# A change to a kernel

A Trainium2 kernel in raw Bass. Each change is traced through the code before it is run; then its result is given, and at the end why.

## The inputs

From the reference program:

~~~python
D_MODEL = 1024
BATCH = 1
SEQ = 512
DEPTH = 1
D_POOL = D_MODEL // 2
POOL_WINDOWS = (2, 4, 8, 16)
POOL_GROUP = D_POOL // len(POOL_WINDOWS)
D_GLA_V = D_MODEL // 2
GLA_HEADS = 4
GLA_DK = (D_GLA_V // 2) // GLA_HEADS
GLA_DV = D_GLA_V // GLA_HEADS
GLA_RANK = 16
GATE_NORM = 16.0
GLA_CHUNK = 64
D_IN = D_POOL + 2 * GLA_HEADS * GLA_DK + 2 * D_GLA_V + 2 * GLA_RANK
N_EXPERTS = 32
N_GROUPS = 4
EXPERTS_PER_GROUP = N_EXPERTS // N_GROUPS
TOP_K = 2
D_FF = 512
MOE_BLOCK = 512
EPS = 1e-6
kernel_name = "hybrid_pool_gla_groupmoe_adaln_encoder"
_drawn_inputs = setup_inputs
def setup_inputs(seed: int = 0) -> dict:
    key = jax.random.key(seed)
    ks = jax.random.split(key, 20)
    f32 = jnp.float32
    nrm = lambda k, shape, scale: jax.random.normal(k, shape, f32) * scale
    L, D = DEPTH, D_MODEL
    return {
        "x": nrm(ks[0], (BATCH, SEQ, D), 1.0),
        "c": nrm(ks[1], (BATCH, D), 1.0),
        "w_mod": nrm(ks[2], (L, D, 6 * D), 0.5 * D ** -0.5),
        "b_mod": nrm(ks[3], (L, 6 * D), 0.02),
        "w_in": nrm(ks[4], (L, D, D_IN), D ** -0.5),
        "w_pool": nrm(ks[5], (L, len(POOL_WINDOWS), POOL_GROUP, POOL_GROUP), POOL_GROUP ** -0.5),
        "pool_scale": 1.0 + nrm(ks[6], (L, D_POOL), 0.02),
        "w_gk_up": nrm(ks[7], (L, 2, GLA_RANK, GLA_HEADS * GLA_DK), GLA_RANK ** -0.5),
        "b_gk": nrm(ks[8], (L, 2, GLA_HEADS * GLA_DK), 0.1),
        "gla_norm_g": 1.0 + nrm(ks[9], (L, GLA_DV), 0.02),
        "w_out": nrm(ks[10], (L, D, D), D ** -0.5),
        "w_router": nrm(ks[11], (D, N_EXPERTS), D ** -0.5),
        "b_router": nrm(ks[12], (N_EXPERTS,), 0.01),
        "w1": nrm(ks[13], (L, N_EXPERTS, D, D_FF), D ** -0.5),
        "w3": nrm(ks[14], (L, N_EXPERTS, D, D_FF), D ** -0.5),
        "w2": nrm(ks[15], (L, N_EXPERTS, D_FF, D), D_FF ** -0.5),
        "final_g": 1.0 + nrm(ks[16], (D,), 0.02),
    }
def setup_inputs(seed=0):
    import zlib
    import numpy as np
    out = dict(_drawn_inputs(seed))
    spreads = {}
    factors = {'pool_scale': 5.452, 'b_gk': 4.255, 'gla_norm_g': 4.331, 'final_g': 2.869}
    for name, (base, spread) in spreads.items():
        noise = np.random.default_rng([zlib.crc32(name.encode()), seed]).standard_normal(out[name].shape)
        drawn = base * np.exp(spread * noise) if base else spread * noise
        out[name] = __import__('jax').numpy.asarray(drawn.astype(out[name].dtype))
    for name, factor in factors.items():
        out[name] = (out[name] * factor).astype(out[name].dtype)
    return out
~~~

## The kernel

This version passes the check below. Parts that the changes do not touch are left out, as marked.

~~~python
from contextlib import ExitStack
import numpy as np
import concourse.bass as bass
from concourse import mybir
F32 = mybir.dt.float32
F32R = mybir.dt.float32r
BF16 = mybir.dt.bfloat16
I32 = mybir.dt.int32
ALU = mybir.AluOpType
ACT = mybir.ActivationFunctionType
AX_X = mybir.AxisListType.X
P = 128
D = 1024
S = 512
KD = D // P
# ... lines 16 to 23 left out
E_N, G_N, EPG = 32, 4, 8
DFF = 512
KF = DFF // P
EPS = 1e-6
CAP = 64
PAIRS = E_N // 2
ROUNDS = S // CAP
UNIT = 4096
RING = 8
SLOTS = 9
# ... lines 34 to 37 left out
XTRA = S * 2 // CAP
HALVES_FIRST = (0, 2, 4, 6, 1, 3, 5, 7)
AHEAD = 2
BUFS = 4
# ... lines 42 to 57 left out
def constants():
# ... lines 59 to 61 left out
    cp[:, 128:192] = 1 + np.arange(CAP)[None]
    cp[:, 192:200] = -CAP * np.arange(ROUNDS)[None]
# ... lines 64 to 97 left out
STREAM = dict(m0=0, m2=1, u=2, m1=3, m3=0, qk=1, m4=MIDDLE, v=3, g=0, m5=2, m6=1, m7=3, wo0=2, wo1=1, m8=3, m9=0,
              m10=3, m11=0)
SUMMED = ["m4", "m5", "m6", "m7", "m10", "m11"]
# ... lines 101 to 103 left out
SPLIT = ["u", "qk", "v", "g", "wo0", "wo1"]
# ... lines 105 to 118 left out
PRE_USES = [list(STREAM.values()).count(i) for i in range(SLOTS)]
def build(nc, A, out, g2_row, x1_row):
    ctx = ExitStack()
    with ctx:
        def sb(name, shape, dt=F32):
            return ctx.enter_context(nc.sbuf_tensor(name, shape, dt))
        def sem(name):
            return ctx.enter_context(nc.semaphore(name))
        first = (nc.sbuf_base + 63) // 64 * 64
        total = RING * UNIT + 4 * UNIT + 3 * D + 976
        def place(name, at, shape, dt=F32):
# ... lines 130 to 133 left out
            return nc.alloc_sbuf_tensor_at(name, shape, dt, offset=first + 4 * at)
        assert first + 4 * total <= nc.sbuf_usable_end
        X1, BIG, MID, LOW = (RING * UNIT + i * UNIT for i in range(4))
        YA = RING * UNIT + 4 * UNIT
# ... lines 138 to 156 left out
        y_hi = place("y_hi", YA, [P, D], F32R)
        y_raw = place("y_raw", YA + D, [P, D])
        y_lo = place("y_lo", YA + D, [P, D], F32R)
# ... lines 160 to 170 left out
        slot_tok = place("slot_tok", BIG + D, [P, BUFS, S], F32R)
# ... lines 172 to 191 left out
        w_slot = take(BUFS + 1)
        row_of = take(BUFS + 1).bitcast(I32)
# ... lines 194 to 262 left out
        hid_t = low[:, 3584:4096].rearrange("p (k s) -> p k s", k=KF)
        bank = [ctx.enter_context(nc.psum_tensor(f"bank{i}", [P, 512], F32)) for i in range(8)]
        def sems(names):
            return [sem(n) for n in names.split()]
        landed = [sem(f"landed{i}") for i in range(SLOTS)]
        x_in = [sem(f"x_in{t}") for t in range(NT)]
        cols_in, ident_in, keep_in, tmp_in, small_in, wr_in, bias_rows_in, bias_in, g2bias_in, mod_summed, consts_kept = sems(
            "cols_in ident_in keep_in tmp_in small_in wr_in bias_rows_in bias_in g2bias_in mod_summed consts_kept")
        job_done, out_scalar, out_vector = sems("job_done out_scalar out_vector")
        vector_chain, pool_chain = sems("vector_chain pool_chain")
        cs_ready, cb_ready, ssq_ready, std_ready, xn_ready = sems("cs_ready cb_ready ssq_ready std_ready xn_ready")
        h_mixed, h_parts, wr_parts, w_hi_ready, w_lo_ready, chunk_used = sems("h_mixed h_parts wr_parts w_hi_ready w_lo_ready chunk_used")
        cat_hi_ready, cat_lo_ready, h2_saved = sems("cat_hi_ready cat_lo_ready h2_saved")
        pads_zero, pooled, neg_abs, gate_exp, softplus, b_ready = sems("pads_zero pooled neg_abs gate_exp softplus b_ready")
        exp_ready, qe_ready, kd_ready, att_zero = sems("exp_ready qe_ready kd_ready att_zero")
        ss_done, ss_root, rst_ready, cat_ready, mix_scaled, h2_scaled, h2_ready, lgt_done, lgt_out, chosen = sems(
            "ss_done ss_root rst_ready cat_ready mix_scaled h2_scaled h2_ready lgt_done lgt_out chosen")
        g2_zero, rows_zero, moe_init = sems("g2_zero rows_zero moe_init")
        ident_rounded = sem("ident_rounded")
        rank_cols, p_ready, gath, turned, xg_ready, pt_psum, pt_ready, w_ready = sems(
            "rank_cols onehot_ready gathered turned xg_ready pt_psum pt_ready w_ready")
        a_done, sil_ready, hid_ready, t_done, hidt_ready = sems(
            "up_done sil_ready hid_ready hid_transposed hidt_ready")
        y_done, yf_ready, yh_ready, yl_ready, c_done, acc_done = sems(
            "down_done yf_ready yh_ready yl_ready combined acc_done")
        listed, x_weights, x_rank, x_hot, x_slots, x_cols, x_pt, x_gath, x_turn, x_xg, x_up, x_sil, x_hid = sems(
            "extra_listed extra_weights extra_rank extra_hot extra_slots extra_cols extra_slots_ready extra_gathered extra_turned extra_xg extra_up extra_silu extra_hid")
        x_t, x_ht, x_down, x_yf, x_yh, x_yl, x_c, x_added, x_end, lists_chain = sems(
            "extra_transposed extra_hidt extra_down extra_yf extra_yh extra_yl extra_combined extra_added extra_end lists_chain")
        fin_table, tail_in, fin_ssq, fin_std, fin_rec, fin, stored = sems(
            "fin_table tail_in fin_ssq fin_std fin_rec fin stored")
        block = ctx.enter_context(nc.Block())
        w_mod, w_in, w_out = A["w_mod"][0], A["w_in"][0], A["w_out"][0]
        def rows(w):
            return w.rearrange("(k p) n -> p k n", p=P)
        def unit(slot, k):
            if slot == MIDDLE:
                return mid.rearrange("p (k n) -> p k n", k=k)
            return ring[:, slot, :].rearrange("p (k n) -> p k n", k=k)
        def pre_source(name):
            if name[0] == "m":
                i = int(name[1:])
                return rows(w_mod)[:, :, i * 512:(i + 1) * 512]
            if name[:2] == "wo":
                i = int(name[2:])
                return rows(w_out)[:, :, i * 512:(i + 1) * 512]
            i = dict(u=0, qk=1, v=2, g=3)[name]
            return rows(w_in)[:, :, i * 512:(i + 1) * 512]
        UNITS, XUNIT = [], []
        for p_ in range(PAIRS):
            UNITS += [(p_, k_) for k_ in range(UPP)]
            if p_ == XPAIR:
                XUNIT = list(range(len(UNITS), len(UNITS) + XUNITS))
                UNITS += [(None, k_) for k_ in range(XUNITS)]
        FIRST = [UNITS.index((p_, 0)) for p_ in range(PAIRS)]
        tail_slot = UNITS.index((PAIRS - 2, 4)) % SLOTS
        assert all(n_ % SLOTS != tail_slot for n_ in range(FIRST[PAIRS - 1], len(UNITS)))
        tail_fg = ring[:, tail_slot, 0:D]
# ... lines 321 to 329 stand in the diff
        def read_out(eng, name):
            if name in OUT_SCALAR:
                eng.wait_ge(out_scalar, OUT_SCALAR.index(name) + 1)
            else:
                eng.wait_ge(out_vector, OUT_VECTOR.index(name) + 1)
        def count_of_blocks(eng):
            return eng.value_load(extra_n[0:1, 0:1], min_val=0, max_val=XTRA)
        def further_rounds(eng, go_on, begin=None):
            blocks = count_of_blocks(eng)
            with eng.If(blocks > 0):
                go_on(0)
                with eng.If(blocks > 1):
                    with eng.Fori(1, XTRA) as j:
                        with eng.If(blocks > j):
                            if begin is not None:
                                begin(j)
                            go_on(j)
        def used_up(eng, name):
            if name[:2] == "wo":
                eng.wait_ge(job_done, JOB[f"{name}3"] + 1)
            elif name in SUMMED:
                eng.wait_ge(mod_summed, KD * (SUMMED.index(name) + 1))
            elif name in SPLIT:
                count = KD * (SPLIT.index(name) + 1)
                eng.wait_ge(w_hi_ready, count)
                eng.wait_ge(w_lo_ready, count)
            else:
                eng.wait_ge(job_done, JOB["mr" + name[1:]] + 1)
        @block.sync
        def _(sp):
            x_r = A["x"][0].rearrange("(t p) n -> p t n", p=P)
            sp.dma_start(cols, A["cols"]).then_inc(cols_in, 16)
            for t in range(NT):
                sp.dma_start(x1[:, t, :], x_r[:, t, :]).then_inc(x_in[t], 16)
            for name, slot in STREAM.items():
                if arrival(name) > 1:
                    used_up(sp, [n for n in NAMES if STREAM[n] == slot][arrival(name) - 2])
# ... lines 367 to 378 stand in the diff
                elif n == 6:
                    sp.wait_ge(job_done, JOB["o3"] + 1)
                    sp.wait_ge(ss_done, 1)
                elif n == 7:
                    sp.wait_ge(job_done, JOB["mb11"] + 1)
                    sp.wait_ge(consts_kept, 1)
                elif n == PRE_SLOTS:
                    sp.wait_ge(job_done, JOB["wo13"] + 1)
                elif n == MIDDLE:
                    sp.wait_ge(job_done, JOB["hT31"] + 1)
                    sp.wait_ge(h2_saved, 16 * NT)
                    sp.wait_ge(gath, 16)
                expert_unit(n)
            sp.wait_ge(moe_init, 1)
            sp.wait_ge(listed, 1)
            blocks_ahead = sp.value_load(extra_n[0:1, 1:2], min_val=AHEAD, max_val=XTRA + AHEAD)
            def slot_used_up(n):
                p, k = UNITS[n]
                if p is None:
                    sp.wait_ge(x_down if k == 2 else x_up, blocks_ahead)
                elif k < 4:
                    sp.wait_ge(a_done, 2 * p + (1 + k // 2))
                else:
                    sp.wait_ge(y_done, 2 * p + 2)
            def extra_units(j):
                e = sp.value_load(extra_e[0:1, bass.ds(j, 1)], min_val=0, max_val=E_N - 1)
                if not isinstance(j, int):
                    sp.wait_ge(x_down, j + AHEAD)
# ... lines 407 to 418 stand in the diff
            for t in range(NT):
                sp.wait_ge(fin, t + 1)
                sp.dma_start(out_r[:, t, :], acc[:, t, :]).then_inc(stored, 16)
            sp.wait_ge(stored, 16 * NT)
        def h2_tile(eng, t):
            eng.wait_ge(h2_ready, t + 1)
        def partial_bank(t):
            return bank[JOB[f"hT{t // 2}{t % 2}"] % 8]
        @block.tensor
        def _(pe):
            mm = nc.tensor.matmul
            todo = iter(JOBS)
            def start(name):
                assert next(todo) == name, name
                j = JOB[name]
                if j >= 8:
                    read_out(pe, JOBS[j - 8])
                return bank[j % 8]
            def slot_in(name, k=KD):
                slot = STREAM[name]
                pe.wait_ge(landed[slot], 16 * arrival(name))
                return unit(slot, k)
            def mod_rows(i, b=None):
                if b is None:
                    b = start(f"mr{i}")
                w = slot_in(f"m{i}")
                for k in range(KD):
                    j = k % 4
                    last = mm(b[32 * j:32 * j + 32, :], cb[:, k, :], w[:, k, :], start=k < 4, stop=k >= 4,
                              tile_position=(0, 32 * j), skip_group_check=True)
                last.then_inc(job_done, 1)
            def mod_columns(b, i):
                read_out(pe, f"mr{i}")
                for j in range(4 * i, 4 * i + 4):
                    last = mm(b[:, j:j + 1], modr[:, j * P:(j + 1) * P], quarter, start=True, stop=True)
# ... lines 454 to 484 left out
            def three(out_, hi, lo, w_h, w_l, k, stop, stationary_w):
                for n, (x_, y_) in enumerate(((hi, w_h), (hi, w_l), (lo, w_h))):
                    lhs, rhs = (y_, x_) if stationary_w else (x_, y_)
                    last = mm(out_, lhs, rhs, start=k == 0 and n == 0, stop=stop and n == 2)
# ... lines 489 to 495 left out
            def product(unit_name, names, a_hi, a_lo, stationary_w, ready=None):
                banks = []
                for k in range(KD):
# ... lines 499 to 501 left out
                    if ready is not None:
                        ready(k)
                    for i in range(4):
                        if k == 0:
                            banks.append(start(names[i]))
                        b = banks[i]
                        s_ = slice(i * P, (i + 1) * P)
# ... lines 509 to 526 left out
            for i in range(4):
                b = start(f"gk{i}")
                mm(b[:, :], wup[:, i // 2, (i % 2) * P:(i % 2 + 1) * P], r_t, start=True, stop=True).then_inc(job_done, 1)
            product("v", [f"v{i}" for i in range(4)], h_hi, h_lo, False)
            for g in range(4):
# ... lines 532 to 534 left out
                mm(b[:, :], wpool[:, g, :], up[:, o + left:o + left + S], start=True, stop=True).then_inc(job_done, 1)
            product("g", [f"g{i}" for i in range(4)], h_hi, h_lo, True)
            for d in range(2):
                for pr in range(2):
                    b = start(f"kdt{d}{pr}")
                    pe.wait_ge(kd_ready, 2 * d + pr + 1)
                    for t in range(NT):
                        c = slice(t * P, (t + 1) * P)
                        last = nc.tensor.transpose(b[:, c], kd[:, d, pr, c], ident)
                    last.then_inc(job_done, 1)
            for d in range(2):
                for pr in range(2):
                    b = [start(f"att{d}{2 * pr + hh}") for hh in range(2)]
                    pe.wait_ge(qe_ready, 2 * d + pr + 1)
                    for t in range(NT):
                        c = slice(t * P, (t + 1) * P)
                        for hh in range(2):
                            r = slice(hh * DK, (hh + 1) * DK)
                            last = mm(b[hh][:, c], ke[r, d, pr, c], qe[r, d, pr, c], start=True, stop=True)
# ... lines 554 to 556 left out
            def updates(d, pr):
                read_out(pe, f"kdt{d}{pr}")
                b = [start(f"upd{d}{pr}{par}") for par in range(2)]
                for t in range(NT):
                    for hh in range(2):
                        for par in range(2):
                            r = slice(par * CHUNK, (par + 1) * CHUNK)
                            h = 2 * pr + hh
                            last = mm(b[par][hh * DK:(hh + 1) * DK, t * P:(t + 1) * P],
# ... lines 566 to 569 left out
            def summed_rows(i):
# ... lines 571 to 573 left out
                mm(b[:, :], ones, mod_sum[n], start=True, stop=True).then_inc(job_done, 1)
            def outputs(pr):
# ... lines 576 to 578 left out
                for t in range(NT):
                    for hh in range(2):
                        h = 2 * pr + hh
                        mm(b[hh][:, t * P:(t + 1) * P], v_s[:, t, h * DV:(h + 1) * DV], att[:, h, t * P:(t + 1) * P],
# ... lines 583 to 589 left out
                    for n, (d, ch, si) in enumerate(parts):
                        c = slice(ch * CHUNK, (ch + 1) * CHUNK)
                        for hh in range(2):
                            r = slice(hh * DK, (hh + 1) * DK)
                            last = mm(b[hh][:, c], st[d][r, pr, si, :], qe[r, d, pr, c], start=False, stop=n == len(parts) - 1)
# ... lines 595 to 607 left out
            for i in (8, 9):
                b = start(f"mb{i}")
                read_out(pe, f"mr{i}")
                mm(b[:, :], sel, mrow[:, i - 8, :], start=True, stop=True).then_inc(job_done, 1)
            squares = bank[JOB["rb3"] % 8]
            def sums_of_squares():
                for h in range(HEADS):
                    read_out(pe, f"o{h}")
                    last = mm(squares[32 * h:32 * h + 32, :], ones[:, 0:32], sq[:, h, :], start=True, stop=True,
                              tile_position=(0, 32 * h), skip_group_check=True)
                last.then_inc(ss_done, 1)
            def norms_spread():
                pe.wait_ge(rst_ready, 1)
                for h in range(HEADS):
                    b = norm_banks[h]
                    r_ = slice(32 * h, 32 * h + 32)
                    mm(b[:, :], sel[r_, :], rst[r_, :], start=True, stop=True, tile_position=(32 * h, 0)).then_inc(job_done, 1)
# ... lines 625 to 635 left out
            def second_half(t):
                b = start(f"wo1{t}")
                s_ = slice(t * P, (t + 1) * P)
# ... lines 639 to 648 left out
            def router(t):
                read_out(pe, f"hT{t}1")
                for k in range(KD):
                    j = k % 4
                    last = mm(partial_bank(t)[32 * j:32 * j + 32, 0:P], wrt[:, k, :], h2t[:, k, t * P:(t + 1) * P],
                              start=k < 4, stop=k >= 4, tile_position=(0, 32 * j), skip_group_check=True)
                last.then_inc(lgt_done, 1)
            def logits(t):
                pe.wait_ge(lgt_out, max(t, 1) + 1)
                return mm(lg[:, t * E_N:(t + 1) * E_N], logits_t[:, t * P:(t + 1) * P], fold_r, start=True, stop=True)
# ... lines 659 to 682 left out
            h2_transposed(2)
            router(1)
            unread(6, wo13_bank)
            pe.wait_ge(lgt_out, 1)
            h2_transposed(3)
            router(2)
            start("lg")
            logits(0)
            logits(1)
            router(3)
            logits(2)
            logits(3).then_inc(job_done, 1)
            unread(62, wo13_bank)
            b = start("rk")
            pe.wait_ge(chosen, 1)
            for t in range(NT):
                for u in range(t + 1):
                    last = mm(b[:, t * E_N:(t + 1) * E_N], lower_b if u == t else ones_b, chosen_b[:, u, :],
                              start=u == 0, stop=u == t)
            last.then_inc(job_done, 1)
            b = start("cnt")
            for u in range(NT):
                last = mm(b[:, 0:E_N], ones_b, chosen_b[:, u, :], start=u == 0, stop=u == NT - 1)
            last.then_inc(job_done, 1)
            pe.wait_ge(out_vector, len(OUT_VECTOR))
            pe.wait_ge(out_scalar, len(OUT_SCALAR))
# ... lines 709 to 714 stand in the diff
                by_k = rows_[:, :].rearrange("s (p k) -> s k p", k=KD)
                for k in range(KD):
                    g = (G0, G1)[k // 4]
                    last = nc.tensor.transpose(g[:, (k % 4) * P:(k % 4 + 1) * P], by_k[:, k, :], ident)
                    if k % 4 == 3:
                        last.then_inc(done, 1)
            def turn_hid():
                by_k = hid.rearrange("s (p k) -> s k p", k=KF)
                for k in range(KF):
                    last = nc.tensor.transpose(TB[:, k * P:(k + 1) * P], by_k[:, k, :], ident)
                return last
            def slots_to_partitions():
                for e in range(2):
                    for t in range(NT):
                        mm(A1[e * CAP:(e + 1) * CAP, 0:5], onehot[:, t, e * CAP:(e + 1) * CAP],
                           pair_cols[:, t, e, :], start=t == 0, stop=t == NT - 1)
# ... lines 731 to 739 stand in the diff
                                  unit(n % SLOTS, KD)[:, k, :], start=k == 0, stop=k == KD - 1)
                return last
            def down_half(n0, hf):
                bk = (Y0, Y1)[hf]
                for k in range(KF):
                    for e in range(2):
                        n = n0 + 4 + e
                        last = mm(bk[e * CAP:(e + 1) * CAP, :], hid_t[:, k, e * CAP:(e + 1) * CAP],
# ... lines 748 to 753 stand in the diff
                mm(bk[:, :], slot_tok[:, buf, t * P:(t + 1) * P], hi[:, c], start=True, stop=False)
                return mm(bk[:, :], slot_tok[:, buf, t * P:(t + 1) * P], lo[:, c], start=False, stop=True)
            def extra_up_product(xb):
                for k in range(KD):
                    for at_, w in ((0, 1), (1, 0)):
                        c = slice(at_ * CAP, (at_ + 1) * CAP)
                        last = mm(A1[c, :], xb[:, k, c], unit(XUNIT[w] % SLOTS, KD)[:, k, :], start=k == 0, stop=k == KD - 1)
                return last
            def extra_down_product():
                for k in range(KF):
                    for hf in range(2):
                        last = mm(Y0[hf * CAP:(hf + 1) * CAP, :], hid_t[:, k, 0:CAP],
                                  unit(XUNIT[2] % SLOTS, KF)[:, k, hf * 512:(hf + 1) * 512],
                                  start=k == 0, stop=k == KF - 1)
                return last
            def extra_combine_group(g, bk):
                t, hf = g // 2, g % 2
                r = slice(hf * CAP, (hf + 1) * CAP)
                mm(bk[:, :], extra_slots[r, t * P:(t + 1) * P], extra_y_hi[r, :], start=True, stop=False)
                return mm(bk[:, :], extra_slots[r, t * P:(t + 1) * P], extra_y_lo[r, :], start=False, stop=True)
            def turn(q):
                pe.wait_ge(gath, 16 * q + 16)
                turn_rows(xg_rows, turned)
            pe.wait_ge(moe_init, 1)
            pe.wait_ge(ident_rounded, 1)
            unread(7, Y0)
            pe.wait_ge(p_ready, 1)
            slots_to_partitions().then_inc(pt_psum, 1)
            unread(5, Y0)
            pe.wait_ge(p_ready, 2)
            pe.wait_ge(pt_ready, 1)
            pe.wait_ge(w_ready, 1)
            slots_to_partitions().then_inc(pt_psum, 1)
            unread(42, Y0)
            turn(0)
            def extra_begin(j):
                pe.wait_ge(pt_ready, XPAIR + 2)
                pe.wait_ge(w_ready, XPAIR + 2)
                pe.wait_ge(x_hot, j + 1)
                slots_to_partitions().then_inc(x_slots, 1)
            def pair(p):
                n0 = FIRST[p]
                before = p > 0
# ... lines 797 to 802 stand in the diff
                def combine(groups):
# ... lines 804 to 810 stand in the diff
                    pe.wait_ge(x_cols, 1)
                    pe.wait_ge(x_pt, 1)
                if before:
                    pe.wait_ge(sil_ready, p)
                weights(0)
                up_product(n0, xg[:, p % 2], 0).then_inc(a_done, 1)
                if p == XPAIR + 1:
                    pe.wait_ge(x_end, pe.value_load(extra_n[0:1, 1:2], min_val=AHEAD, max_val=XTRA + AHEAD))
                if before:
                    pe.wait_ge(yl_ready, 2 * p)
                    pe.wait_ge(pt_ready, p + 1 + min(to_come, 1))
                    pe.wait_ge(hidt_ready, p)
                    combine(range(4))
                    pe.wait_ge(hid_ready, p)
                weights(1)
                up_product(n0, xg[:, p % 2], 1).then_inc(a_done, 1)
                if before:
                    combine(range(4, 8))
                    pe.wait_ge(acc_done, 8 * p - 8 + 5)
                pe.wait_ge(hid_ready, p + 1)
                turn_hid().then_inc(t_done, 1)
                if nxt > 1:
                    pe.wait_ge(p_ready, p + 3)
                    if before:
                        pe.wait_ge(acc_done, 8 * p - 8 + 6)
                    else:
                        pe.wait_ge(pt_ready, 2)
                    pe.wait_ge(sil_ready, p + 1)
                    slots_to_partitions().then_inc(pt_psum, 1)
                if nxt > 0:
                    turn(p + 1)
# ... lines 842 to 850 stand in the diff
                p = XPAIR
                xb = xg[:, p % 2]
                pe.wait_ge(xg_ready, 2 * p + 4)
                pe.wait_ge(x_gath, 16 * j + 16)
                turn_rows(xg_rows, x_turn)
                pe.wait_ge(x_cols, j + 1)
                pe.wait_ge(x_xg, 2 * j + 2)
                pe.wait_ge(x_weights, 48 * j + 48)
                extra_up_product(xb).then_inc(x_up, 1)
                pe.wait_ge(x_hid, j + 1)
                turn_hid().then_inc(x_t, 1)
                pe.wait_ge(x_ht, j + 1)
                pe.wait_ge(yl_ready, 2 * p + 2)
                extra_down_product().then_inc(x_down, 1)
                pe.wait_ge(x_yl, j + 1)
                pe.wait_ge(x_pt, j + 1)
                for i, g in enumerate(HALVES_FIRST):
                    extra_combine_group(g, BLOCK_BANKS[i]).then_inc(x_c, 1)
                pe.wait_ge(x_added, 8 * j + 2)
                if not isinstance(j, int):
                    pe.wait_ge(x_added, 8 * j + 8)
            pe.wait_ge(listed, 1)
            for p in range(PAIRS):
                pair(p)
                if p == XPAIR:
# ... lines 876 to 881 stand in the diff
                combine_group(g, (PAIRS - 1) % BUFS, y_hi, y_lo, EXTRA_BANKS[i]).then_inc(c_done, 1)
        def part_free(eng, c):
            if c >= DEPTH:
                u, k = divmod(c - DEPTH, KD)
                if k < KD - 1:
                    eng.wait_ge(chunk_used, (KD - 1) * u + k + 1)
                else:
                    eng.wait_ge(job_done, JOB[LAST_JOB[u]] + 1)
        def wo_part_free(eng, c):
            hf, k = divmod(c - 4 * KD, KD)
            if hf == 0:
                eng.wait_ge(job_done, JOB["g3"] + 1)
            elif k < KD - 1:
                eng.wait_ge(chunk_used, (KD - 1) * 4 + k + 1)
            else:
                eng.wait_ge(job_done, JOB["wo03"] + 1)
        def raw_chunk(c):
            slot = STREAM[SPLIT[c // KD]]
            return unit(slot, KD)[:, c % KD, :]
        @block.scalar
        def _(act):
            a = nc.scalar.activation
            act.dma_start(cp, A["const_keep"]).then_inc(ident_in, 16)
            act.wait_ge(cols_in, 16)
            a(cs, col["c"], ACT.Silu).then_inc(cs_ready, 1)
            for t in range(NT):
                act.wait_ge(x_in[t], 16)
# ... lines 909 to 914 left out
            def high_parts(c0, c1):
                for c in range(c0, c1):
                    name = SPLIT[c // KD]
                    if c % KD == 0 or c == c0:
                        act.wait_ge(landed[STREAM[name]], 16 * arrival(name))
# ... lines 920 to 1039 left out
            def partial_sums(t):
                act.wait_ge(lgt_done, t + 1)
                c = slice(t * P, (t + 1) * P)
# ... lines 1043 to 1066 left out
            A1, A3, TB, Y0, Y1, G0, G1, CA = bank
            slots_bank = CA[:, :].bitcast(BF16)[:, 0:S]
            def take_turned(buf, hf):
                return nc.scalar.copy(xg[:, buf, 4 * hf:4 * hf + 4, :].rearrange("p k s -> p (k s)"), (G0, G1)[hf][:, :])
# ... lines 1071 to 1084 left out
            def pair(p):
                to_come = PAIRS - 1 - p
# ... lines 1087 to 1091 left out
                nc.scalar.copy(hid_t.rearrange("p k s -> p (k s)"), TB[:, :]).then_inc(hidt_ready, 1)
                if to_come > 1:
                    take_slots(p + 2, (p + 2) % BUFS)
                if to_come > 0:
# ... lines 1096 to 1098 left out
                for hf in range(2):
                    c = slice(hf * 512, (hf + 1) * 512)
                    act.wait_ge(yf_ready, 2 * p + 1 + hf)
                    nc.scalar.copy(y_hi[:, c], y_raw[:, c]).then_inc(yh_ready, 1)
            def extra_go_on(j):
# ... lines 1104 to 1107 left out
                a(sil[0:CAP, :], A1[CAP:2 * CAP, :], ACT.Silu).then_inc(x_sil, 1)
                act.wait_ge(x_t, j + 1)
                nc.scalar.copy(hid_t.rearrange("p k s -> p (k s)"), TB[:, :]).then_inc(x_ht, 1)
# ... lines 1111 to 1113 left out
            for p in range(PAIRS):
# ... lines 1115 to 1119 left out
            for t in range(NT):
                act.wait_ge(acc_done, 8 * (PAIRS - 1) + HALVES_FIRST.index(2 * t + 1) + 1)
# ... lines 1122 to 1125 left out
        def _(dve):
# ... lines 1127 to 1143 left out
            def mod_cols(half):
                b = full(dve, f"mcol{half}")
                sh, sc = slice(4 * half, 4 * half + 4), slice(8 + 4 * half, 12 + 4 * half)
# ... lines 1147 to 1178 left out
            def mod_steps(n0, n1):
                for n in range(n0, n1):
                    i, k = divmod(n, KD)
                    slot = STREAM[SUMMED[i]]
                    if k == 0:
                        dve.wait_ge(landed[slot], 16 * arrival(SUMMED[i]))
# ... lines 1185 to 1190 left out
                    v.scalar_tensor_tensor(mod_sum[i], unit(slot, KD)[:, k, :], cs[:, k:k + 1], mod_sum[i],
# ... lines 1192 to 1229 left out
            def mod_row(i):
                b = full(dve, f"mb{i}")
                c = slice((i % 2) * 512, (i % 2 + 1) * 512)
                dst = (g1b, sh2b, sc2b, g2b)[(i - 4) // 2]
                if dst is sc2b:
# ... lines 1235 to 1296 left out
            def residual(hf, t):
                b = full(dve, f"wo{hf}{t}")
                c = slice(hf * 512, (hf + 1) * 512)
# ... lines 1300 to 1341 left out
            def first_of(onehot_out, values, target, n, iota_n, taken=None):
                link(v.tensor_tensor(onehot_out, values, target.unsqueeze(2).to_broadcast([P, NT, n]), ALU.is_equal))
                link(v.scalar_tensor_tensor(onehot_out, onehot_out, -100.0, iota_n, ALU.mult, ALU.add))
                if taken is not None:
                    link(v.scalar_tensor_tensor(onehot_out, taken, 1000.0, onehot_out, ALU.mult, ALU.add))
                link(v.tensor_reduce(rt_m, onehot_out, AX_X, ALU.min))
                link(v.tensor_tensor(onehot_out, onehot_out, rt_m.unsqueeze(2).to_broadcast([P, NT, n]), ALU.is_equal))
            link(v.tensor_reduce(rt_top, rt_gs, AX_X, ALU.max))
            first_of(rt_goh, rt_gs, rt_top, G_N, iota_g)
            goh4 = rt_goh.unsqueeze(3).to_broadcast(big4)
            link(v.tensor_tensor(gview(rt_tmp), gview(rt_sel), goh4, ALU.mult))
            link(v.tensor_reduce(rt_in, gview(rt_tmp).rearrange("p t g e -> p t e g"), AX_X, ALU.add))
            link(v.tensor_tensor(rt_srt, rt_srt, goh4, ALU.mult))
            link(v.tensor_reduce(rt_t12, rt_srt[:, :, :, 0:2].rearrange("p t g e -> p t e g"), AX_X, ALU.add))
            first_of(rt_oh1, rt_in, rt_t12[:, :, 0], EPG, iota_e)
            first_of(rt_oh2, rt_in, rt_t12[:, :, 1], EPG, iota_e, taken=rt_oh1)
            link(v.tensor_tensor(rt_oh1, rt_oh1, rt_oh2, ALU.add))
            link(v.tensor_tensor(gview(rt_a), goh4, rt_oh1.unsqueeze(2).to_broadcast(big4), ALU.mult))
            v.tensor_copy(chosen_b, rt_a).then_inc(chosen, 1)
            link(v.tensor_tensor(gwt[:, :, 0:E_N], rt_a, rt_s, ALU.mult))
            link(v.tensor_reduce(rt_m, gwt[:, :, 0:E_N], AX_X, ALU.add))
            link(v.reciprocal(rt_m, rt_m))
            weights = gwt[:, :, 0:E_N]
            link(v.tensor_tensor(weights, weights, rt_m.unsqueeze(2).to_broadcast([P, NT, E_N]), ALU.mult))
            b = full(dve, "rk")
            v.scalar_tensor_tensor(rankm[:, :, 0:E_N], b[:, 0:NT * E_N].rearrange("p (t e) -> p t e", t=NT), 1.0, rt_a,
                                   ALU.add, ALU.mult).then_inc(out_vector, 1)
            b = full(dve, "cnt")
            v.tensor_copy(held, b[:, 0:E_N]).then_inc(out_vector, 1)
            dve.wait_ge(out_vector, len(OUT_VECTOR))
            for i in range(3):
                link(v.tensor_copy(w_parts[:, :, 0:E_N, i], weights))
                if i < 2:
# ... lines 1375 to 1380 stand in the diff
            def one_hot(ranks, weights, off, cols_ready, cols_count):
                v.tensor_scalar(rank_pair, ranks, off, None, ALU.add).then_inc(cols_ready, 1)
                v.tensor_copy(pair_cols[:, :, :, 0:3], weights)
                dve.wait_ge(cols_ready, cols_count)
                return v.tensor_tensor(onehot[:, :, :].rearrange("p t (e s) -> p (t e) s", e=2),
                                       rank_pair.rearrange("p t e -> p (t e)").unsqueeze(2).to_broadcast([P, NT * 2, CAP]),
                                       iota8, ALU.is_equal)
            def one_hot_pair(q):
                e = slice(2 * q, 2 * q + 2)
                return one_hot(rankm[:, :, e], w_parts[:, :, e, :], 0.0, rank_cols, q + 1).then_inc(p_ready, 1)
            def to_columns(buf):
                v.tensor_reduce(w_slot[:, buf:buf + 1], A1[:, 0:3], AX_X, ALU.add)
                return v.tensor_scalar(row_of[:, buf:buf + 1], A1[:, 3:4], A1[:, 4:5], float(S), ALU.add, ALU.add)
            def slot_columns(q, buf):
                dve.wait_ge(pt_psum, q + 1)
                to_columns(buf).then_inc(w_ready, 1)
            def weighted(raw, buf, hf):
                c = slice(hf * 512, (hf + 1) * 512)
                return v.scalar_tensor_tensor(raw[:, c], (Y0, Y1)[hf][:, :], w_slot[:, buf:buf + 1], g2b[:, c], ALU.mult, ALU.mult)
            def low_part(lo, raw, hi, hf):
                c = slice(hf * 512, (hf + 1) * 512)
                return v.tensor_tensor(lo[:, c], raw[:, c], hi[:, c].bitcast(F32), ALU.subtract)
            def add_group(g, bk):
                t, hf = g // 2, g % 2
                c = slice(hf * 512, (hf + 1) * 512)
                return v.tensor_tensor(acc[:, t, c], acc[:, t, c], bk[:, :], ALU.add)
# ... lines 1407 to 1413 stand in the diff
            slot_columns(0, 0)
            one_hot_pair(1)
            slot_columns(1, 1)
            n_lists = [0]
            def then(ins):
                n_lists[0] += 1
                ins.then_inc(lists_chain, 1)
                dve.wait_ge(lists_chain, n_lists[0])
            rounds_off = offs[:, 1:ROUNDS].unsqueeze(1).to_broadcast([P, E_N, ROUNDS - 1])
            j_plus_1 = iota[:, 0:XTRA]
            j_by_e = j_plus_1.unsqueeze(2).to_broadcast([P, XTRA, E_N])
            then(v.scalar_tensor_tensor(over, held.unsqueeze(2).to_broadcast([P, E_N, ROUNDS - 1]), -1.0, rounds_off,
                                        ALU.mult, ALU.is_lt))
            v.memset(one32, 1.0)
            then(v.tensor_reduce(blocks, over, AX_X, ALU.add))
            then(v.tensor_tensor_scan(blocks_to, one32, blocks, 0.0, ALU.mult, ALU.add))
            then(v.tensor_tensor(before_j, blocks_to.unsqueeze(1).to_broadcast([P, XTRA, E_N]), j_by_e, ALU.is_lt))
            then(v.tensor_reduce(list_e, before_j, AX_X, ALU.add))
            v.tensor_scalar(extra_e, list_e, float(E_N - 1), None, ALU.min)
            then(v.tensor_tensor(before_j, before_j, blocks.unsqueeze(1).to_broadcast([P, XTRA, E_N]), ALU.mult))
            then(v.tensor_reduce(list_r, before_j, AX_X, ALU.add))
            then(v.tensor_tensor(list_r, j_plus_1, list_r, ALU.subtract))
            v.tensor_scalar(extra_r, list_r, float(ROUNDS - 1), None, ALU.min)
            v.tensor_copy(extra_n[:, 0:1], blocks_to[:, E_N - 1:E_N])
            v.tensor_scalar(extra_n[:, 1:2], blocks_to[:, E_N - 1:E_N], float(AHEAD), None, ALU.add).then_inc(listed, 1)
            def extra_begin(j):
                e = dve.value_load(extra_e[0:1, bass.ds(j, 1)], min_val=0, max_val=E_N - 1)
# ... lines 1441 to 1444 left out
                to_columns(BUFS).then_inc(x_cols, 1)
            def pair(p):
                to_come = PAIRS - 1 - p
                if to_come > 1:
# ... lines 1449 to 1457 left out
                if to_come > 1:
                    slot_columns(p + 2, (p + 2) % BUFS)
                if p == XPAIR - 1:
                    extra_begin(0)
                for hf in range(2):
                    dve.wait_ge(y_done, 2 * p + 1 + hf)
                    weighted(y_raw, p % BUFS, hf).then_inc(yf_ready, 1)
                    dve.wait_ge(yh_ready, 2 * p + 1 + hf)
                    low_part(y_lo, y_raw, y_hi, hf).then_inc(yl_ready, 1)
            def extra_go_on(j):
                buf = BUFS
                dve.wait_ge(x_sil, j + 1)
                v.tensor_tensor(hid[0:CAP, :], sil[0:CAP, :], A1[0:CAP, :], ALU.mult).then_inc(x_hid, 1)
                dve.wait_ge(x_down, j + (AHEAD + 1))
                for hf in range(2):
                    r_ = slice(hf * CAP, (hf + 1) * CAP)
                    ins = v.scalar_tensor_tensor(extra_y_raw[r_, :], Y0[r_, :], w_slot[r_, buf:buf + 1],
# ... lines 1475 to 1479 left out
                for i, g in enumerate(HALVES_FIRST):
                    dve.wait_ge(x_c, j * 8 + (i + 1))
                    add_group(g, BLOCK_BANKS[i]).then_inc(x_added, 1)
                dve.wait_ge(x_added, 8 * j + 8)
                dve.sem_inc(x_end, 1)
            for p in range(PAIRS):
# ... lines 1486 to 1488 left out
            for i, g in enumerate(HALVES_FIRST):
                dve.wait_ge(c_done, 8 * (PAIRS - 1) + i + 1)
                add_group(g, EXTRA_BANKS[i]).then_inc(acc_done, 1)
# ... lines 1492 to 1499 left out
        def _(pool):
# ... lines 1501 to 1547 left out
            def extra_gather(j):
                pool.wait_ge(x_cols, j + 1)
                pool.wait_ge(turned, 2 * XPAIR + 4)
                gather(xg_rows, BUFS).then_inc(x_gath, 16)
                pool.wait_ge(x_turn, 2 * j + 2)
            for q in range(PAIRS):
# ... lines 1554 to 1556 left out
                gather(xg_rows, q % BUFS).then_inc(gath, 16)
# ... lines 1558 to 1597 left out
~~~

## The check

Each version is built for the chip and then run in the instruction-level simulator with its race detector on. The run must end, and the outputs must be finite and agree with the reference within bounds. A version can fail by a data race, a semaphore race, a deadlock, NaN or inf, wrong values, a read of memory that it has not written, or a refusal by the build. The simulator fills memory that was never written with NaN and refuses most reads of bytes that still belong to an earlier tile. The race detector takes semaphore waits and drains, with what follows from them, as order. Queue order serves between TensorE's matmuls and transposes, except in the row-tile case below; on another engine it does not order a compute instruction's write after an earlier compute instruction's read, whatever the distance. It also counts as data races, when nothing orders them, two engines on one PSUM bank and 32-partition quadrant, reads included; two matmuls from different row tiles of one tiling mode into one bank and quadrant; and two Pool instructions in which different Q7 cores both read or both write the same 16 partitions, the cores being counted from each operand's start partition. A wait on an engine's compute instruction covers its earlier compute instructions. Most reads of SBUF or PSUM bytes last written under another tensor's name are refused, padding included.

## Change 1, to the kernel above

~~~diff
--- before.py
+++ after.py
@@ -321,9 +321,11 @@
         w1_r = A["w1"][0].rearrange("e (p k) n -> p e k n", p=P)
         w3_r = A["w3"][0].rearrange("e (p k) n -> p e k n", p=P)
         w2_r = A["w2"][0].rearrange("e (p k) n -> p e k n", p=P)
+        LAST_HALVES = range(len(UNITS) - 4, len(UNITS))
         def landed_at(n):
             slot = n % SLOTS
-            return 16 * (PRE_USES[slot] + len([m for m in range(slot, n + 1, SLOTS) if UNITS[m][0] is not None]))
+            loads = [2 if m in LAST_HALVES else 1 for m in range(slot, n + 1, SLOTS) if UNITS[m][0] is not None]
+            return 16 * (PRE_USES[slot] + sum(loads))
         def full(eng, name):
             eng.wait_ge(job_done, JOB[name] + 1)
             return bank[JOB[name] % 8]
@@ -367,12 +369,13 @@
                 elif slot == MIDDLE:
                     sp.wait_ge(job_done, JOB["xT7"] + 1)
                 sp.dma_start(unit(slot, KD), pre_source(name)).then_inc(landed[slot], 16)
-            def expert_unit(n):
+            def expert_unit(n, half=None):
                 slot = n % SLOTS
                 pair, k = UNITS[n]
                 e = 2 * pair + k % 2
                 w, kk = ((w1_r, KD), (w3_r, KD), (w2_r, KF))[k // 2]
-                sp.dma_start(unit(slot, kk), w[:, e, :, :]).then_inc(landed[slot], 16)
+                r = slice(0, kk) if half is None else slice(half * kk // 2, (half + 1) * kk // 2)
+                sp.dma_start(unit(slot, kk)[:, r, :], w[:, e, r, :]).then_inc(landed[slot], 16)
             for n in (3, 6, 2, 0, 7, 1, 4, 5, 8):
                 if n < PRE_SLOTS:
                     used_up(sp, [m for m in NAMES if STREAM[m] == n][-1])
@@ -407,12 +410,18 @@
                 for n, w, kk in zip(XUNIT, (w1_r, w3_r, w2_r), (KD, KD, KF)):
                     src = w[:, bass.ds(e, 1), :, :].rearrange("p e k n -> p (e k) n")
                     sp.dma_start(unit(n % SLOTS, kk), src).then_inc(x_weights, 16)
-            for n in range(SLOTS, len(UNITS)):
+            for n in range(SLOTS, LAST_HALVES[0]):
                 slot_used_up(n - SLOTS)
                 if n not in XUNIT:
                     expert_unit(n)
                 elif n == XUNIT[-1]:
                     further_rounds(sp, extra_units)
+            for n in (LAST_HALVES[0], LAST_HALVES[2]):
+                slot_used_up(n - SLOTS)
+                slot_used_up(n + 1 - SLOTS)
+                for half in range(2):
+                    for e in range(2):
+                        expert_unit(n + e, half)
             sp.wait_ge(y_done, 2 * (PAIRS - 1))
             sp.dma_start(tail_fg, A["final_g"].rearrange("(a n) -> a n", a=1).to_broadcast([P, D])).then_inc(tail_in, 16)
             out_r = out[0].rearrange("(t p) n -> p t n", p=P)
@@ -709,6 +718,7 @@
             A1, A3, TB, Y0, Y1, G0, G1, CA = bank
             slots_bank = CA[:, :].bitcast(BF16)
             SUM_BANKS = (TB, CA, Y0, Y1)
+            LAST_SUM_BANKS = (TB, CA, G0, G1)
             EXTRA_BANKS = (TB, CA, A1, A3, G0, G1, Y1, Y0)
             BLOCK_BANKS = (A1, A3, TB, CA, G0, G1, Y1, Y0)
             def turn_rows(rows_, done):
@@ -731,9 +741,14 @@
                 for t in range(NT):
                     last = nc.tensor.transpose(slots_bank[:, t * P:(t + 1) * P], onehot[:, t, :], ident_b[:, :])
                 return last
+            def half_landed(n, half):
+                for e in range(2):
+                    pe.wait_ge(landed[(n + e) % SLOTS], landed_at(n + e) - 16 * (1 - half))
             def up_product(n0, xb, w):
                 bk = (A1, A3)[w]
                 for k in range(KD):
+                    if n0 + 2 * w in LAST_HALVES and k % (KD // 2) == 0:
+                        half_landed(n0 + 2 * w, k // (KD // 2))
                     for e in range(2):
                         n = n0 + 2 * w + e
                         last = mm(bk[e * CAP:(e + 1) * CAP, :], xb[:, k, e * CAP:(e + 1) * CAP],
@@ -748,6 +763,17 @@
                                   unit(n % SLOTS, KF)[:, k, hf * 512:(hf + 1) * 512],
                                   start=k == 0, stop=k == KF - 1)
                 return last
+            def last_down(n0):
+                for half in range(2):
+                    half_landed(n0 + 4, half)
+                    for hf in range(2):
+                        for k in range(half * KF // 2, (half + 1) * KF // 2):
+                            for e in range(2):
+                                last = mm((Y0, Y1)[hf][e * CAP:(e + 1) * CAP, :], hid_t[:, k, e * CAP:(e + 1) * CAP],
+                                          unit((n0 + 4 + e) % SLOTS, KF)[:, k, hf * 512:(hf + 1) * 512],
+                                          start=k == 0, stop=k == KF - 1)
+                        if half == 1:
+                            last.then_inc(y_done, 1)
             def combine_group(g, buf, hi, lo, bk):
                 t, hf = g // 2, g % 2
                 c = slice(hf * 512, (hf + 1) * 512)
@@ -797,6 +823,8 @@
                 to_come = PAIRS - 1 - p
                 nxt = min(to_come, 2)
                 def weights(k):
+                    if k > 0 and to_come == 0:
+                        return
                     for e in range(2):
                         n = n0 + 2 * k + e
                         pe.wait_ge(landed[n % SLOTS], landed_at(n))
@@ -804,7 +832,8 @@
                     for g in groups:
                         if g >= 4:
                             pe.wait_ge(acc_done, 8 * p - 8 + (g - 3))
-                        combine_group(g, (p - 1) % BUFS, y_hi, y_lo, SUM_BANKS[g % 4]).then_inc(c_done, 1)
+                        banks = SUM_BANKS if to_come > 0 else LAST_SUM_BANKS
+                        combine_group(g, (p - 1) % BUFS, y_hi, y_lo, banks[g % 4]).then_inc(c_done, 1)
                 pe.wait_ge(xg_ready, 2 * p + 2)
                 pe.wait_ge(w_ready, p + 1 + min(to_come, 1))
                 if p == XPAIR:
@@ -842,9 +871,12 @@
                 if p == XPAIR - 1:
                     extra_begin(0)
                 weights(2)
-                if before:
+                if before and to_come > 0:
                     pe.wait_ge(acc_done, 8 * p)
                 pe.wait_ge(hidt_ready, p + 1)
+                if to_come == 0:
+                    last_down(n0)
+                    return
                 for hf in range(2):
                     down_half(n0, hf).then_inc(y_done, 1)
             def extra_go_on(j):
@@ -876,6 +908,7 @@
                     further_rounds(pe, extra_go_on, extra_begin)
             pe.wait_ge(pt_ready, PAIRS)
             pe.wait_ge(sil_ready, PAIRS)
+            pe.wait_ge(acc_done, 8 * (PAIRS - 1))
             for i, g in enumerate(HALVES_FIRST):
                 if i % 4 == 0:
                     pe.wait_ge(yl_ready, 2 * PAIRS - 1 + i // 4)
@@ -1375,6 +1408,7 @@
                     link(v.tensor_tensor(weights, weights, w_parts[:, :, 0:E_N, i], ALU.subtract))
             A1, A3, TB, Y0, Y1, G0, G1, CA = bank
             SUM_BANKS = (TB, CA, Y0, Y1)
+            LAST_SUM_BANKS = (TB, CA, G0, G1)
             EXTRA_BANKS = (TB, CA, A1, A3, G0, G1, Y1, Y0)
             BLOCK_BANKS = (A1, A3, TB, CA, G0, G1, Y1, Y0)
             iota8 = iota.unsqueeze(1).to_broadcast([P, NT * 2, CAP])
@@ -1407,7 +1441,7 @@
             def add_up(p, groups):
                 for g in groups:
                     dve.wait_ge(c_done, 8 * p - 8 + (g + 1))
-                    add_group(g, SUM_BANKS[g % 4]).then_inc(acc_done, 1)
+                    add_group(g, (SUM_BANKS if p < PAIRS - 1 else LAST_SUM_BANKS)[g % 4]).then_inc(acc_done, 1)
             dve.wait_ge(job_done, len(JOBS))
             dve.wait_ge(out_scalar, len(OUT_SCALAR))
             one_hot_pair(0)
~~~

### Trace

1. The diff, hunk by hunk.
- `LAST_HALVES` names the last four units, and `landed_at` counts two loads for each of them.
- `expert_unit(n, half)` moves half of the k rows of a ring slot and increments `landed[slot]`.
- The sp loop stops at `LAST_HALVES[0]`. Two new groups issue halves in the order (half 0: n, n+1), (half 1: n, n+1).
- `LAST_SUM_BANKS` is (TB, CA, G0, G1) on the tensor and vector engines.
- `half_landed` waits inside `up_product`.
- `last_down` is a down product in two k halves on Y0 and Y1.
- `weights(k)` returns early for k > 0 in the last pair, and `combine` and `add_up` switch banks there.
- `acc_done >= 8 * p` before the down product is dropped for the last pair, and `acc_done >= 8 * (PAIRS - 1)` is added before the final combine.

2. Unit numbers. `UPP` and `XUNITS` are in left-out lines. The code uses k = 0..5 per pair and three sources for `XUNIT`, so the counts are 6 and 3, giving 16*6 + 3 = 99 units. With `XPAIR` before the last pair (`p == XPAIR + 1` is used), `FIRST[15]` = 93. Units 93, 94 are w1, 95, 96 are w3 and 97, 98 are w2. `LAST_HALVES` is 95..98, in slots 5, 6, 7, 8. The slices are `half * kk // 2`: for kk = 8, rows 0..3 and 4..7; for kk = 4, rows 0..1 and 2..3. They cover the unit once.

3. Does sp deadlock on the paired `slot_used_up` calls? For n = 95 the calls take units 86 and 87. Unit 86 is (13, 5), waiting `y_done >= 28`. Unit 87 is (14, 0), waiting `a_done >= 29`. For n = 97 they take units 88 (`a_done >= 29`) and 89 = (14, 2) (`a_done >= 30`). All are met by pairs 13 and 14, whose weights are units up to 92, issued earlier in the first loop. No cycle arises. The overwritten bytes of slots 5 to 8 have had their readers waited for.

4. Is the tail slot hit? `UNITS.index((14, 4))` = 91, slot 1. Units 93..98 use slots 3..8. The `tail_fg` load still waits `y_done >= 30`. This closes.

5. Semaphore counts for slot 5. Let B be the total when unit 86 has landed. `landed_at(95)` = B + 32, since `loads` adds 2 for unit 95. `half_landed(95, 0)` waits B + 16, and `half_landed(95, 1)` waits B + 32. The arithmetic agrees with two DMAs of 16 each, so no wait is unreachable.

6. Which increments can meet B + 16? The sp lines are:
`for half in range(2): for e in range(2): expert_unit(n + e, half)`
For n = 95 the queue gets 95 half 0 (`landed[5]` += 16), 96 half 0 (`landed[6]` += 16), 95 half 1 (`landed[5]` += 16), 96 half 1 (`landed[6]` += 16). No wait stands between the two DMAs on `landed[5]`, so both are in flight together.
The Trainium skill's page DMA: Bandwidth & Descriptors says that a DMA runs on up to 16 engines that finish independently, each posting its own +1, and that when two DMAs in flight share a semaphore, a wait for the first's count can pass before the first has fully landed, because the second's early increments fill the count. It also says that completion is not first-in first-out per issuing engine. Here the count B + 16 may be made of, say, 15 increments from half 0 and one from half 1.

7. Does anything else order half 0 before the read? The tensor engine in pair 15 runs `weights(1)`, which now returns at once because `to_come == 0`. It then enters `up_product(n0, ..., 1)`, where `n0 + 2 * w` = 95 is in `LAST_HALVES`. At k = 0 it does `pe.wait_ge(landed[5], B + 16)` and `pe.wait_ge(landed[6], ...)`. The next instruction reads `unit(5, KD)[:, 0, :]`. The other waits at that point (`yl_ready`, `pt_ready`, `hidt_ready`, `hid_ready`) concern other engines' work and not these DMAs. Nothing separates them, so the partial wait can be met by increments of either DMA. That is a semaphore race by its own description, and the matmul's read of half 0's rows has no firm order after its write.

8. Is it the same in `last_down`? `half_landed(97, 0)` waits for `landed[7]` and `landed[8]` at total minus 16, while half 1 of units 97 and 98 may be in flight behind it without a wait. The ambiguity is identical. The waits with half = 1 ask for the full total of both DMAs, so those are sound.

9. Contrast with the untouched waits. On `landed`, each earlier load of a slot is issued after `slot_used_up`, whose product waited for the previous load's full count, so only one DMA per slot semaphore is in flight. `x_weights` has three in flight, yet it is awaited only at 48 per round. The partial wait is new with this change.

10. PSUM banks in the last pair. Combine groups 2, 3, 6, 7 go to G0 and G1. Their former readers, the scalar copies of `xg` for pair 15, are covered by `pe.wait_ge(xg_ready, 2 * p + 2)` = 32, and no turn follows in that pair. Groups 6 and 7 rewrite G0 and G1 after `acc_done` 115 and 116. The vector engine's `add_up` picks `LAST_SUM_BANKS` for p = 15 as well, so the banks match.

11. Y0 and Y1 without `acc_done >= 120`. Their previous readers are `weighted` for pair 14, covered by `yl_ready >= 30`, and the adds of pair 14's combine, covered by the wait for `acc_done >= 117`. No combine of pair 15 touches them. Within `last_down`, k = 0 has `start` and k = 1..3 accumulate. Expert e = 0 sits on partitions 0..63 and e = 1 on 64..127, separate quadrants, so neither start clears the other. Y0 is left between halves, and Y1's start is in another bank. The increments of `y_done` come at half 1, once for each hf. This closes.

12. The final combine. EXTRA_BANKS starts with TB, CA, then A1, A3, G0, G1. The new `acc_done >= 120` covers the last adds from CA, G0 and G1. TB's later reader is the hidden copy, waited for by `hidt_ready >= 16`. A1 and A3 are covered by `sil_ready` and `hid_ready`. Nothing breaks there.

13. Weighing. The build sees only legal slices, and no deadlock or bank fault shows. The one fault stands in steps 6 to 8: an intermediate wait on a semaphore that two unordered DMAs share. It is in the program on every schedule, first at the w3 units of pair 15. The detector should report it as a wait that different increments can meet, before any value differs. A data race report on the same bytes is the second possibility. The forecast is a semaphore race.

Verdict before the run: it fails with a semaphore race (chance of passing: 8 in 100).

### Result

The version failed with a semaphore race.

~~~text
SemaphoreRace: PE (I-3826) waits for semaphore $105 landed5 >= 176, which can be met by SP (I-404) (incremented it to 176) and also by SP (I-406) (incremented it to 192): on hardware the wait may pass after either.
~~~

## Trying a fix

Step 6 already finds this fault. `landed5 >= 176` is its B + 16 wait for unit 95, so B is 160; I-404 is half 0 and I-406 is half 1. The second half needs its own semaphore. Units 96, 97 and 98 share the slip on slots 6 to 8 and get the same cure.

~~~diff
--- before.py
+++ after.py
@@ -266,4 +266,5 @@
             return [sem(n) for n in names.split()]
         landed = [sem(f"landed{i}") for i in range(SLOTS)]
+        second_landed = [sem(f"second_landed{i}") for i in range(4)]
         x_in = [sem(f"x_in{t}") for t in range(NT)]
         cols_in, ident_in, keep_in, tmp_in, small_in, wr_in, bias_rows_in, bias_in, g2bias_in, mod_summed, consts_kept = sems(
@@ -325,6 +326,5 @@
         def landed_at(n):
             slot = n % SLOTS
-            loads = [2 if m in LAST_HALVES else 1 for m in range(slot, n + 1, SLOTS) if UNITS[m][0] is not None]
-            return 16 * (PRE_USES[slot] + sum(loads))
+            return 16 * (PRE_USES[slot] + len([m for m in range(slot, n + 1, SLOTS) if UNITS[m][0] is not None]))
         def full(eng, name):
             eng.wait_ge(job_done, JOB[name] + 1)
@@ -376,5 +376,6 @@
                 w, kk = ((w1_r, KD), (w3_r, KD), (w2_r, KF))[k // 2]
                 r = slice(0, kk) if half is None else slice(half * kk // 2, (half + 1) * kk // 2)
-                sp.dma_start(unit(slot, kk)[:, r, :], w[:, e, r, :]).then_inc(landed[slot], 16)
+                done = second_landed[n - LAST_HALVES[0]] if half == 1 else landed[slot]
+                sp.dma_start(unit(slot, kk)[:, r, :], w[:, e, r, :]).then_inc(done, 16)
             for n in (3, 6, 2, 0, 7, 1, 4, 5, 8):
                 if n < PRE_SLOTS:
@@ -744,5 +745,8 @@
             def half_landed(n, half):
                 for e in range(2):
-                    pe.wait_ge(landed[(n + e) % SLOTS], landed_at(n + e) - 16 * (1 - half))
+                    if half == 1:
+                        pe.wait_ge(second_landed[n + e - LAST_HALVES[0]], 16)
+                    else:
+                        pe.wait_ge(landed[(n + e) % SLOTS], landed_at(n + e))
             def up_product(n0, xb, w):
                 bk = (A1, A3)[w]
~~~

Each semaphore now has one half in flight: 176 on `landed5` can come only from half 0, and each of the four new semaphores is used once, reaching 16. `landed_at` again counts one load per unit. The half 1 waits follow the half 0 waits on PE, so both halves are ordered before their reads. Four more semaphores should fit. The remaining risk is a hidden fault in the changed banks or the dropped `acc_done` wait, though their printed waits close. Chance of passing: 88 in 100.

The patched version passed the check.

The run confirms that a separate semaphore for each second half cures the race; the patched version was not run on a chip. Units 95 to 98 still arrive in halves, with the same `half_landed` points and no added order between the loads. Four more semaphores are the price. The new banks and the moved `acc_done` wait passed only together with the rest, so no run proves any of them alone.

## Why change 1 failed

The deciding rule is in the Trainium skill's page DMA: Bandwidth & Descriptors: the engines of a DMA post their increments independently, so two DMAs in flight on one semaphore can fill a count before the first has landed. A chip could therefore read stale rows of half 0. Before the change each expert unit put one DMA on its `landed[slot]`, and the tensor engine awaited the full count.

The trace in hindsight. The forecast was right, and steps 5 to 7 decided it. Step 9 is false in "each earlier load of a slot is issued after `slot_used_up`": that function guards only loads from `range(SLOTS, ...)` on; units 0 to 8 and repeat `STREAM` loads follow `used_up` or `job_done` waits, and a first `STREAM` load of a slot other than `MIDDLE` has no reuse wait. Its conclusion is not hurt. Step 2's six units a pair and three extra ones rest on left-out lines, which the printed `landed5` fits. Step 3's unit names also need an `XPAIR` below 13, whose value is left out too. The patched version keeps the printed bank and `acc_done` edits, so the conclusions of steps 10 to 12 stand in the simulator. Step 8's second site, `half_landed(97, 0)`, is not named by the message.

To carry over. When several DMAs share a semaphore, check each wait below the full total: it can be met by a later DMA's increments unless these are ordered after that wait or after the increments that it counts. Where the DMAs are to stay in flight together, give the parts that are awaited separately different semaphores.
